# A change to a kernel

A Trainium2 kernel in raw Bass. Each change is traced through the code before it is run; then its result is given, and at the end why.

## The inputs

From the reference program:

~~~python
D_MODEL = 1024
BATCH = 1
SEQ = 256
DEPTH = 1
DEC_BATCH = 8
DEC_SEQ = 4
PAST_LEN = 1024
PAGE_SIZE = 128
ATTN_WIDTH = D_MODEL // 2
SSM_WIDTH = D_MODEL - ATTN_WIDTH
HEAD_DIM = 64
N_HEADS = ATTN_WIDTH // HEAD_DIM
DILATED_GROUPS = ((128, 1), (512, 4), (2048, 16))
MAX_WINDOW = max(w for w, _ in DILATED_GROUPS)
SSM_GROUP = 16
N_SSM_GROUPS = SSM_WIDTH // SSM_GROUP
SSM_STATE = 64
MIX_IN = 3 * ATTN_WIDTH + SSM_WIDTH
N_EXPERTS = 32
TOP_K = 4
D_FF = D_MODEL
SWIGLU_LIMIT = 7.0
SWIGLU_ALPHA = 1.702
MOE_BLOCK = 128
RMS_EPS = 1e-5
NEG_INF = -1e30
kernel_name = "hymba_dilated_s5_moe_step"
~~~

The reference program's inputs, by name, type and shape:

~~~text
x_prompt: float32 [1, 256, 1024]
x_sample: float32 [8, 4, 1024]
cache_k: float32 [1, 8, 1024, 8, 64]
cache_v: float32 [1, 8, 1024, 8, 64]
state_ssm_re: float32 [1, 8, 32, 64]
state_ssm_im: float32 [1, 8, 32, 64]
norm_mix_g: float32 [1, 1024]
w_in: float32 [1, 1024, 2048]
attn_out_norm_g: float32 [1, 512]
ssm_a_re: float32 [1, 32, 64]
ssm_a_im: float32 [1, 32, 64]
ssm_log_dt: float32 [1, 32]
ssm_b_re: float32 [1, 32, 64, 16]
ssm_b_im: float32 [1, 32, 64, 16]
ssm_c_re: float32 [1, 32, 16, 64]
ssm_c_im: float32 [1, 32, 16, 64]
ssm_d: float32 [1, 32, 16]
w_glu: float32 [1, 512, 512]
b_glu: float32 [1, 512]
ssm_out_norm_g: float32 [1, 512]
w_out: float32 [1, 1024, 1024]
norm_ffn_g: float32 [1, 1024]
w_router: float32 [1, 1024, 32]
b_router: float32 [1, 32]
w_moe1: float32 [1, 32, 1024, 2048]
b_moe1: float32 [1, 32, 2048]
w_moe2: float32 [1, 32, 1024, 1024]
b_moe2: float32 [1, 32, 1024]
norm_final_g: float32 [1024]
~~~

## The kernel

This version passes the check below. Parts that the changes do not touch are left out, as marked.

~~~python
from contextlib import ExitStack
import numpy as np
import concourse.bass as bass
from concourse import mybir
# ... lines 5 to 11 stand in the diff
P = 128
D = 1024
J = D // P
SEQ, NB, NSEQ = 256, 8, 4
NS = NB * NSEQ
NTOK = SEQ + NS
TILES = [(0, P), (P, P), (SEQ, NS)]
H, HD = 8, 64
# ... lines 20 to 26 stand in the diff
EPS = 1e-5
ALPHA, LIMIT = 1.702, 7.0
NEG = -1e30
# ... lines 30 to 36 left out
NPIECE = 12
C_ID, C_TRI, C_BP, C_BS, C_IOTA, C_GM = 0, 128, 256, 640, 1472, 1856
# ... lines 39 to 44 left out
def constants():
# ... lines 46 to 56 left out
    for half in range(2):
        at = C_BS + 512 + 160 * half
# ... lines 59 to 65 left out
def decoder_step(nc, I, O):
    with ExitStack() as ctx:
        def sb(name, shape, dt=F32):
            return ctx.enter_context(nc.sbuf_tensor(name, shape, dt))
# ... lines 70 to 78 stand in the diff
        v_cache = kv[:, 2 * 2560:6 * 2560].rearrange("p (s n) -> p s n", s=4)
        w_out = ring[:, 4:6, :].rearrange("p s n -> p (s n)").rearrange("p (j n) -> p j n", j=J)
        con = sb("con", [P, C_ALL])
        ident = con[:, C_ID:C_ID + P]
        tri = con[:, C_TRI:C_TRI + P]
        iota = con[:, C_IOTA:C_IOTA + 384]
        gmask = con[:, C_GM:C_GM + P]
# ... lines 86 to 109 stand in the diff
        prb = tmp[:, 768:1536].rearrange("p (b n) -> p b n", b=2)
        ptb = tmp[:, 1536:2304].rearrange("p (b n) -> p b n", b=2)
        s_s = tmp[:, 768:1440]
        p_s = tmp[:, 1440:2112]
        p_T = tmp[:, 2112:2880]
# ... lines 115 to 135 stand in the diff
        PA_LR, PA_LI, PA_RD, PA_TH, PA_R, PA_C, PA_S, PA_AR, PA_AI, PA_FR, PA_FI = range(11)
        s5 = ring[:, 4:6, :].rearrange("p s n -> p (s n)")
        s5_at = [0]
# ... lines 139 to 158 left out
        st_out = sb("st_out", [P, 4, P])
        wr = sb("wr", [P, J, NEXP])
        vec = sb("vec", [P, 64])
        gmx, dsk, bgl, gat, gss = (vec[:, 0:8], vec[:, 8:12], vec[:, 12:16], vec[:, 16:20], vec[:, 20:24])
        bro = sb("bro", [P, NEXP])
        ones = sb("ones", [P, P])
        kvg = uni[:, 4608:5760]
# ... lines 166 to 173 stand in the diff
        tidx = sb("tidx", [P, 3, 8], U32)
        oh = sb("oh", [P, 3, 2, TOPK, NEXP])
        cnt = sb("cnt", [P, NEXP], I32)
        ps = ctx.enter_context(nc.psum_tensor("ps", [P, 8, 512], F32))
        names = """x con prm win0 win1 wglu wout late gff gfi kload0 kload1 vload0 vload1 vload2 vload3 out ss ms
# ... lines 179 to 190 stand in the diff
        def keys_to(n):
            b, rt = divmod(n, 5)
            return kT4[:, b % 2, :, P * rt:P * rt + P] if rt < 4 else kT1[:, b % 2]
# ... lines 194 to 215 stand in the diff
            with eng.Fori(0, NEXP) as e:
                count = eng.value_load(cnt[0:1, bass.ds(e, 1)], min_val=0, max_val=NTOK)
                with eng.If(count > CAP):
                    with eng.Fori(1, CHUNKS) as c:
                        with eng.If(count > c * CAP):
                            chunk(eng.snap(done, min_val=0, max_val=NEXP * CHUNKS), e, c * CAP, False)
                            eng.reg_add(done, done, 1)
                chunk(eng.snap(done, min_val=0, max_val=NEXP * CHUNKS), e, 0, True)
                eng.reg_add(done, done, 1)
            return eng.snap(done, min_val=0, max_val=NEXP * CHUNKS)
        @block.sync
        def _(sp):
            sp.dma_start(x[:, 0:2, :], I["x_prompt"][0].rearrange("(t p) d -> p t d", p=P)).then_inc(S["x"], 16)
            sp.dma_start(x[0:NS, 2, :], I["x_sample"].rearrange("b t d -> (b t) d")).then_inc(S["x"], 16)
            sp.dma_start(con[:, 0:P], I["con"][:, 0:P]).then_inc(S["con"], 16)
# ... lines 231 to 233 left out
            def late(dst, src):
                sp.dma_start(dst, src).then_inc(S["late"], 16)
# ... lines 236 to 241 left out
            sp.dma_start(con[:, P:], I["con"][:, P:]).then_inc(S["con_rest"], 16)
            for g in range(3):
                sp.dma_start(w_in[:, g, :, :], wv[:, g]).then_inc(S["win1"], 16)
            sp.dma_start(w_glu[:, :, :], I["w_glu"][0].rearrange("(j p) n -> p j n", p=P)).then_inc(S["wglu"], 16)
# ... lines 246 to 257 left out
            def load_values(b):
                if b >= 4:
                    sp.wait_ge(S["pv"], b - 3)
# ... lines 261 to 271 left out
            sp.dma_start(w_out, I["w_out"][0].rearrange("(j p) n -> p j n", p=P)).then_inc(S["wout"], 16)
# ... lines 273 to 275 left out
            for a, nm in enumerate("kv"):
                sp.dma_start(O[nm + "_p"].rearrange("a b (t p) h e -> p (a b t) (h e)", p=P), kv_rows[:, a, 0:2, :]).then_inc(S["out"], 16)
                sp.dma_start(O[nm + "_s"].rearrange("a b t h e -> (a b t) (h e)"), kv_rows[0:NS, a, 2, :]).then_inc(S["out"], 16)
            sp.wait_ge(S["sto"], 1)
            for r, nm in enumerate(("re_p", "im_p")):
                sp.dma_start(O[nm].rearrange("a b (i g) n -> (a b i) (g n)", g=2), st_out[0:NI, r, :]).then_inc(S["out"], 16)
            for r, nm in enumerate(("re_s", "im_s")):
# ... lines 283 to 321 stand in the diff
            sp.wait_ge(S["out"], 16 * 10)
        @block.gpsimd
        def _(pool):
            chain = [0]
            def link(ins):
                chain[0] += 1
                ins.then_inc(S["chain_p"], 1)
                pool.wait_ge(S["chain_p"], chain[0])
# ... lines 330 to 334 left out
            while m < HALF:
# ... lines 336 to 349 left out
                if 2 * m == HALF:
                    ins.then_inc(S["etab_half"], 1)
# ... lines 352 to 382 left out
            for t in range(NSEQ):
# ... lines 384 to 387 left out
                link(tt(tq(3), pr, ai, ALU.mult))
                tt(tq(4), tq(0), tq(1), ALU.subtract)
                link(tt(tq(5), tq(2), tq(3), ALU.add))
# ... lines 391 to 402 stand in the diff
            def link(ins):
                chain[0] += 1
                ins.then_inc(S["chain_a"], 1)
                act.wait_ge(S["chain_a"], chain[0])
            def small(dst, src):
                act.dma_start(dst, src).then_inc(S["prm"], 16)
            A = act.activation
            with nc.allow_non_contiguous_dma(reason="parameters of a few hundred words"):
                act.dma_start(gmx, I["norm_mix_g"][0].rearrange("(p j) -> p j", j=J)).then_inc(S["gmx"], 16)
# ... lines 412 to 422 left out
            act.wait_ge(S["init"], 1)
# ... lines 424 to 427 left out
            A(st[:, 3:6], st[:, 3:6], ACT.Sqrt).then_inc(S["rt"], 1)
            act.wait_ge(S["gmx"], 16)
            for n, j in enumerate(range(1, J, 2)):
                act.wait_ge(S["xT_ps"], j + 1)
                A(accT[:, j, :], ps[:, 4 + j % 4, 0:NTOK], ACT.Copy, scale=gmx[:, j:j + 1]).then_inc(S["xT_a"], 1)
# ... lines 433 to 443 left out
            for c in range(4):
                for g in range(2):
                    rows, at = slice(64 * g, 64 * g + 64), 8 * c + 4 * g
                    ins = A(qz[rows, c, :, at:at + 4], qkvu[rows, c, SEQ:].rearrange("p (b t) -> p b t", t=NSEQ), ACT.Copy)
            ins.then_inc(S["qbd"], 1)
            for n in range(6):
                a, t = divmod(n, 3)
                rows = TILES[t][1]
# ... lines 452 to 507 left out
            A(kvg, kvg, ACT.Sigmoid, scale=G_A).then_inc(S["gel2"], 1)
            for b in range(4):
                act.wait_ge(S["glu_ps"], b + 1)
                A(kvg.rearrange("p (b t) -> p b t", b=4)[:, b, :], ps[:, 4 + b, 0:NTOK], ACT.Sigmoid, bias=bgl[:, b:b + 1]).then_inc(S["glu"], 1)
            act.wait_ge(S["aTs"], 4)
            act.wait_ge(S["sq"], 1)
            A(sqa, aT[:, :, :], ACT.Square).then_inc(S["sqA"], 1)
            act.wait_ge(S["ms2"], 1)
            A(st[:, 36:42], st[:, 36:42], ACT.Sqrt).then_inc(S["rt2"], 1)
            for t, (_, n) in enumerate(TILES):
                act.wait_ge(S["x2"], t + 1)
                A(h[0:n, t, :], x[0:n, t, :], ACT.Square, accum_out=st[0:n, 48 + t:49 + t]).then_inc(S["ss3"], 1)
                act.wait_ge(S["ms3"], t + 1)
                A(st[:, 51 + t:52 + t], st[:, 51 + t:52 + t], ACT.Sqrt).then_inc(S["rt3"], 1)
            for j in range(1, J, 2):
                act.wait_ge(S["hT_ps"], j + 1)
                A(accT[:, j, :], ps[:, j, 0:NTOK], ACT.Copy).then_inc(S["xT_a"], 1)
            for t, (_, n) in enumerate(TILES):
                act.wait_ge(S["rout"], t + 1)
# ... lines 527 to 567 stand in the diff
            ins.then_inc(S["ss4"], 1)
            act.wait_ge(S["ms4"], 1)
            A(st[:, 63:66], st[:, 63:66], ACT.Sqrt).then_inc(S["rt4"], 1)
        @block.vector
        def _(dve):
            chain = [0]
            def link(ins):
                chain[0] += 1
                ins.then_inc(S["chain_v"], 1)
                dve.wait_ge(S["chain_v"], chain[0])
            tt, ts, stt = dve.tensor_tensor, dve.tensor_scalar, dve.scalar_tensor_tensor
# ... lines 579 to 586 stand in the diff
            link(dve.reciprocal(st[:, 6:9], st[:, 3:6]))
            for t, (_, n) in enumerate(TILES):
                ins = ts(xn[0:n, t, :], x[0:n, t, :], st[0:n, 6 + t:7 + t], None, ALU.mult)
            ins.then_inc(S["xn"], 1)
            dve.wait_ge(S["gmx"], 16)
            for j in range(0, J, 2):
                dve.wait_ge(S["xT_ps"], j + 1)
                ts(accT[:, j, :], ps[:, 4 + j % 4, 0:NTOK], gmx[:, j:j + 1], None, ALU.mult).then_inc(S["xT_d"], 1)
# ... lines 595 to 598 left out
            tt(st_out[0:NI, 1, :].rearrange("p (g n) -> p g n", g=2), par[0:NI, P:2 * P].rearrange("p (g n) -> p g n", g=2), dtb, ALU.mult).then_inc(S["rows"], 1)
# ... lines 600 to 609 left out
            ts(two, two, PI_IN, -PI_IN, ALU.min, ALU.max).then_inc(S["red"], 1)
            link(dve.tensor_copy(h0[:, :, :], ps[:, 1, 0:2 * P].rearrange("p (r n) -> p r n", r=2)))
            dve.wait_ge(S["con_rest"], 16)
            gm4 = bc(gmask.unsqueeze(1), [P, 4, P])
            tt(cT[:, 0, :].rearrange("p (b n) -> p b n", b=4), ps[:, 2, :].rearrange("p (b n) -> p b n", b=4), gm4, ALU.mult)
            stt(cT[:, 1, :].rearrange("p (b n) -> p b n", b=4), ps[:, 3, :].rearrange("p (b n) -> p b n", b=4), -1.0, gm4, ALU.mult, ALU.mult).then_inc(S["crev"], 1)
# ... lines 616 to 640 left out
            for g in range(2):
                rows = slice(64 * g, 64 * g + 64)
# ... lines 643 to 732 left out
            def maxima(half):
                dve.wait_ge(S["sc"], 4 * half + 4)
                stt(s_s[:, 0:512], ps[:, 6, :], SCALE, con[:, C_BS:C_BS + 512], ALU.mult, ALU.add)
                at = C_BS + 512 + 160 * half
# ... lines 737 to 753 left out
            dve.wait_ge(S["osel"], 1)
            sel_o = ps[:, 0, 0:2 * P].rearrange("p (a c b g t) -> p a c b g t", a=2, c=4, b=4, g=2)
            for half in range(2):
                for g in range(2):
                    rows = slice(64 * g, 64 * g + 64)
                    dst = aT[rows, :, SEQ + 16 * half:SEQ + 16 * half + 16].rearrange("p c (b t) -> p c b t", t=NSEQ)
                    dve.tensor_copy(dst, sel_o[rows, half, :, :, g, :]).then_inc(S["aTs"], 1)
# ... lines 761 to 776 left out
            tt(yS[:, :, :], yS[:, :, :], bc(gss.unsqueeze(2), [P, 4, NTOK]), ALU.mult).then_inc(S["mix"], 1)
            dve.wait_ge(S["ssq"], 1)
            for t, (_, n) in enumerate(TILES):
                ins = ts(st[0:n, 36 + 2 * t:38 + 2 * t], ps[0:n, 0, 2 * t:2 * t + 2], 1.0 / 512, EPS, ALU.mult, ALU.add)
            ins.then_inc(S["ms2"], 1)
            dve.wait_ge(S["rt2"], 1)
# ... lines 783 to 788 stand in the diff
                stt(xv, ps[0:n, b0 + 2:b0 + 4, :], st[0:n, 43 + 2 * t:44 + 2 * t], xv, ALU.mult, ALU.add).then_inc(S["x2"], 1)
                dve.wait_ge(S["ss3"], t + 1)
                ts(st[:, 51 + t:52 + t], st[:, 48 + t:49 + t], 1.0 / D, EPS, ALU.mult, ALU.add).then_inc(S["ms3"], 1)
                dve.wait_ge(S["rt3"], t + 1)
# ... lines 793 to 795 left out
                stt(h[0:n, t, :], x[0:n, t, :], st[0:n, 54 + t:55 + t], g_row[0:n, :], ALU.mult, ALU.mult).then_inc(S["h"], 1)
            for j in range(0, J, 2):
                dve.wait_ge(S["hT_ps"], j + 1)
                dve.tensor_copy(accT[:, j, :], ps[:, j, 0:NTOK]).then_inc(S["xT_d"], 1)
# ... lines 800 to 802 left out
            for t, (_, n) in enumerate(TILES):
                dve.wait_ge(S["lg"], 3)
                lg, msk, gt, t8 = rt_s[0:n, t, 0, :], rt_s[0:n, t, 1, :], rt_s[0:n, t, 2, :], top[0:n, t, 0:8]
# ... lines 806 to 809 left out
                dve.tensor_copy(top[0:n, t, 16:20], tidx[0:n, t, 0:4]).then_inc(S["rout"], 1)
            for t, (_, n) in enumerate(TILES):
                dve.wait_ge(S["gex"], t + 1)
# ... lines 813 to 815 left out
                link(tt(o1, bc(iota[0:n, 0:NEXP].unsqueeze(1), [n, TOPK, NEXP]), bc(top[0:n, t, 16:20].unsqueeze(2), [n, TOPK, NEXP]), ALU.is_equal))
                link(tt(o2, o1, bc(top[0:n, t, 12:16].unsqueeze(2), [n, TOPK, NEXP]), ALU.mult))
                dve.tensor_reduce(rt_s[0:n, t, 1, :], o1.rearrange("p k e -> p e k"), AX, ALU.add)
                link(dve.tensor_reduce(rt_s[0:n, t, 2, :], o2.rearrange("p k e -> p e k"), AX, ALU.add))
                dve.tensor_copy(gate[0:n, :, t], rt_s[0:n, t, 2, :]).then_inc(S["posm"], 1)
            dve.wait_ge(S["posps"], 1)
# ... lines 822 to 897 stand in the diff
            dve.wait_ge(S["gfi"], 16)
            dve.reciprocal(st[:, 66:69], st[:, 63:66]).then_inc(S["ms4"], 1)
            dve.wait_ge(S["ms4"], 2)
            for t, (_, n) in enumerate(TILES):
                stt(x[0:n, t, :], x[0:n, t, :], st[0:n, 66 + t:67 + t], g_row[0:n, :], ALU.mult, ALU.mult).then_inc(S["yfin"], 1)
        @block.tensor
        def _(pe):
            mm, tp = pe.matmul, pe.transpose
# ... lines 906 to 918 left out
            pe.wait_ge(S["rows"], 1)
# ... lines 920 to 947 left out
            def bu(i):
                rows = slice(32 * (i % 4), 32 * (i % 4) + 32)
# ... lines 950 to 952 left out
                for r in range(2):
                    w = bT[rows, r, P * blk:P * blk + P]
                    at = 64 * (i // 2) + NS * r
# ... lines 956 to 968 left out
            def kv_tokens(n):
                a, t = divmod(n, 3)
                t0, rows = TILES[t]
# ... lines 972 to 992 left out
            def key_tile(n):
# ... lines 994 to 998 left out
                for hp in range(4):
                    at = 512 * (n % 5) + P * hp
# ... lines 1001 to 1005 left out
            def prompt_scores(hh):
                b, hp, rows = hh % 2, hh // 2, slice(64 * (hh % 2), 64 * (hh % 2) + 64)
# ... lines 1008 to 1012 left out
            for hh in range(H + 1):
# ... lines 1014 to 1016 left out
                if hh >= 1:
                    g = hh - 1
                    b, hp, rows = g % 2, g // 2, slice(64 * (g % 2), 64 * (g % 2) + 64)
# ... lines 1020 to 1047 left out
            def scores(b):
                rows = slice(32 * (b % 4), 32 * (b % 4) + 32)
# ... lines 1050 to 1054 left out
                for hp in range(4):
                    first, last = hp == 0, hp == 3
# ... lines 1057 to 1070 left out
            def values(b):
                half, b4 = divmod(b, 4)
# ... lines 1073 to 1078 left out
                mm(dst, p_T[0:NS, 640 + 32 * b4:672 + 32 * b4], kv_rows[0:NS, 1, 2, :], start=False, stop=True,
                   skip_group_check=True).then_inc(S["pv"], 1)
# ... lines 1081 to 1093 left out
            for half in range(2):
                for hp in range(4):
                    own = ident.rearrange("p (b r) -> p b r", b=4)[:, :, 8 * hp:8 * hp + 8]
                    at = P * half + 32 * hp
# ... lines 1098 to 1115 left out
            for t, (t0, n) in enumerate(TILES):
                b0 = 4 * (t % 2)
                if t == 2:
                    pe.wait_ge(S["x2"], 1)
# ... lines 1120 to 1124 left out
                ins.then_inc(S["wo_ps"], 1)
            pe.wait_ge(S["h"], 3)
            for j in range(J):
                for t, (t0, n) in enumerate(TILES):
                    ins = tp(ps[:, j, t0:t0 + n], h[0:n, t, j::J], ident[0:n, 0:n])
                ins.then_inc(S["hT_ps"], 1)
            pe.wait_ge(S["xT_a"], 8)
            pe.wait_ge(S["xT_d"], 8)
            for t, (t0, n) in enumerate(TILES):
                for j in range(J):
                    ins = mm(ps[0:n, 0, 32 * t:32 * t + 32], accT[:, j, t0:t0 + n], wr[:, j, :], start=(j == 0), stop=(j == J - 1))
                ins.then_inc(S["lg"], 1)
            pe.wait_ge(S["posm"], 3)
            for t, (t0, n) in enumerate(TILES):
                for u in range(t + 1):
                    m = TILES[u][1]
                    w = tri[0:m, 0:n] if u == t else ones[0:m, 0:n]
                    mm(ps[0:n, 1, 32 * t:32 * t + 32], w, rt_s[0:m, u, 1, :], start=(u == 0), stop=(u == t))
            for u in range(3):
                m = TILES[u][1]
                ins = mm(ps[:, 1, 96:128], ones[0:m, :], rt_s[0:m, u, 1, :], start=(u == 0), stop=(u == 2))
                if u == 0:
                    ins.then_inc(S["selT_ps"], 1)
            ins.then_inc(S["posps"], 1)
            for t, (t0, n) in enumerate(TILES):
                ins = tp(ps[0:NEXP, 4, t0:t0 + n], rt_s[0:n, t, 2, :], ident[0:n, 0:n])
# ... lines 1151 to 1246 stand in the diff
_OUTS = [("y_p", (1, SEQ, D)), ("y_s", (NB, NSEQ, D)), ("k_p", (1, 1, SEQ, H, HD)), ("v_p", (1, 1, SEQ, H, HD)),
         ("re_p", (1, 1, 32, 64)), ("im_p", (1, 1, 32, 64)), ("k_s", (1, NB, NSEQ, H, HD)), ("v_s", (1, NB, NSEQ, H, HD)),
         ("re_s", (1, NB, 32, 64)), ("im_s", (1, NB, 32, 64))]
# ... lines 1250 to 1255 left out
    arrays, ins, outs = {}, {}, {}
# ... lines 1257 to 1259 left out
        ins[name] = nc.dram_tensor(f"in_{name}_dram", a.shape, _mybir.dt.from_np(a.dtype), kind="ExternalInput").ap()
# ... lines 1261 to 1265 left out
~~~

## The check

Each version is built for the chip and then run in the instruction-level simulator with its race detector on. The run must end, and the outputs must be finite and agree with the reference within bounds. A version can fail by a data race, a semaphore race, a deadlock, NaN or inf, wrong values, a read of memory that it has not written, or a refusal by the build. The simulator fills memory that was never written with NaN and refuses most reads of bytes that still belong to an earlier tile. The race detector takes semaphore waits and drains, with what follows from them, as order. Queue order serves between TensorE's matmuls and transposes, except in the row-tile case below; on another engine it does not order a compute instruction's write after an earlier compute instruction's read, whatever the distance. It also counts as data races, when nothing orders them, two engines on one PSUM bank and 32-partition quadrant, reads included; two matmuls from different row tiles of one tiling mode into one bank and quadrant; and two Pool instructions in which different Q7 cores both read or both write the same 16 partitions, the cores being counted from each operand's start partition. A wait on an engine's compute instruction covers its earlier compute instructions. Most reads of SBUF or PSUM bytes last written under another tensor's name are refused, padding included.

## Change 1, to the kernel above

~~~diff
--- before.py
+++ after.py
@@ -5,7 +5,6 @@
 F32 = mybir.dt.float32
 I32 = mybir.dt.int32
 U32 = mybir.dt.uint32
-FR = mybir.dt.float32r
 ALU = mybir.AluOpType
 ACT = mybir.ActivationFunctionType
 AX = mybir.AxisListType.X
@@ -20,7 +19,8 @@
 SCALE = HD ** -0.5
 PAST = 1024
 NEXP, TOPK, DFF = 32, 4, 1024
-CAP = 128
+CAP = 32
+NQ = D // (P // CAP)
 CHUNKS = -(-NTOK // CAP)
 NI = 16
 HALF = SEQ // 2
@@ -70,9 +70,8 @@
         def sem(name):
             return ctx.enter_context(nc.semaphore(name))
         ring = sb("ring", [P, 6, 4096])
-        ring_at = nc.sbuf_base - 6 * 4096 * 4
         tmp = sb("tmp", [P, 4096])
-        ring_w = ring[:, 0:3, :].rearrange("p s n -> p (s n)").rearrange("p (s n) -> p s n", s=6)
+        ring_w = ring[:, :, :].rearrange("p s n -> p (s n)").rearrange("p (s n) -> p s n", s=NPIECE)
         w_in = ring[:, 0:4, :].rearrange("p s n -> p (s n)").rearrange("p (g j n) -> p g j n", g=4, j=J)
         kv = ring[:, 0:4, :].rearrange("p s n -> p (s n)")
         k_cache = kv[:, 0:2 * 2560].rearrange("p (s n) -> p s n", s=2)
@@ -86,24 +85,28 @@
         x = sb("x", [P, 3, D])
         accT = sb("accT", [P, J, NTOK])
         uni = sb("uni", [P, 9440])
-        uni_at = nc.sbuf_base - 9440 * 4
         qkvu = uni[:, 0:16 * NTOK].rearrange("p (c t) -> p c t", c=16)
         kT4 = uni[:, 4608:8704].rearrange("p (b c n) -> p b c n", b=2, c=4)
         kT1 = kv[:, 6 * 2560:6 * 2560 + 1024].rearrange("p (b c n) -> p b c n", b=2, c=4)
         xn = uni[:, 0:3 * D].rearrange("p (t d) -> p t d", t=3)
         e_tab = uni[:, 4608:8704].rearrange("p (r i t) -> p r i t", r=2, i=NI)
         h = uni[:, 0:3072].rearrange("p (t d) -> p t d", t=3)
-        o = 3072
-        sel = uni[:, o:o + 384].rearrange("p (t s) -> p t s", t=3)
-        selg = uni[:, o + 384:o + 768].rearrange("p (t s) -> p t s", t=3)
-        glu_b = uni[:, o + 768:o + 1280]
-        sig = uni[:, o + 1280:o + 1792]
-        lin = uni[:, o + 1792:o + 2816].rearrange("p (b n) -> p b n", b=2)
-        mid = uni[:, o + 2816:o + 3840].rearrange("p (b n) -> p b n", b=2)
-        posm = uni[:, o + 3840:o + 3936].rearrange("p (e t) -> p e t", e=NEXP)
-        gate = uni[:, o + 3936:o + 4032].rearrange("p (e t) -> p e t", e=NEXP)
-        o += 4032
-        b2_rows = uni[0:NEXP, o:o + D]
+        at = [3072]
+        def moe_buf(n):
+            at[0] += n
+            return uni[:, at[0] - n:at[0]]
+        sel = moe_buf(3 * CAP).rearrange("p (t s) -> p t s", t=3)
+        selg = moe_buf(3 * P).rearrange("p (t q s) -> p t q s", t=3, s=CAP)
+        pick = moe_buf(CAP)
+        xs = moe_buf(NQ)
+        xe = moe_buf(NQ).rearrange("p (m c) -> p m c", c=P)
+        glu_b, sig, lin, mid = (moe_buf(NQ) for _ in range(4))
+        mt = moe_buf(NQ).rearrange("p (m c) -> p m c", c=P)
+        y = moe_buf(512)
+        selT = moe_buf(3 * P)
+        posm = moe_buf(NEXP * 3).rearrange("p (e t) -> p e t", e=NEXP)
+        gate = moe_buf(NEXP * 3).rearrange("p (e t) -> p e t", e=NEXP)
+        b2_rows = uni[0:NEXP, 8128:8128 + D]
         g_row = con[:, C_BP:C_BP + D]
         e_tmp = tmp[:, 0:2048].rearrange("p (a i t) -> p a i t", a=2, i=NI)
         scb = tmp[:, 0:768].rearrange("p (b n) -> p b n", b=2)
@@ -115,21 +118,10 @@
         qz = tmp[:, 2880:3904].rearrange("p (c b n) -> p c b n", c=4, b=NB)
         o_s = [tmp[:, 0:512], tmp[:, 768:1280]]
         kv_rows = sb("kv_rows", [P, 2, 3, 512])
-        b1b = kv_rows[:, :, :, :].rearrange("p a t n -> p (a t n)")[:, 0:2 * DFF]
+        b1_rows = kv_rows[:, :, :, :].rearrange("p a t n -> p (a t n)")[:, 0:2 * DFF]
         yS = sb("yS", [P, 4, NTOK])
-        y_at = nc.sbuf_base - 4 * NTOK * 4
         aT = sb("aT", [P, 4, NTOK])
         w_glu = sb("w_glu", [P, 4, 512])
-        KB = 1024
-        w_hi = nc.alloc_sbuf_tensor_at("w_hi", [P, 4, 2048], FR, offset=ring_at + 48 * KB)
-        w_lo = nc.alloc_sbuf_tensor_at("w_lo", [P, 4, 2048], FR, offset=ring_at + 80 * KB)
-        xe_hi = nc.alloc_sbuf_tensor_at("xe_hi", [P, J, CAP], FR, offset=y_at)
-        xe_lo = nc.alloc_sbuf_tensor_at("xe_lo", [P, J, CAP], FR, offset=y_at + 4 * KB)
-        y_hi = nc.alloc_sbuf_tensor_at("y_hi", [P, D], FR, offset=uni_at + 4 * o)
-        y_lo = nc.alloc_sbuf_tensor_at("y_lo", [P, D], FR, offset=uni_at + 4 * (o + D))
-        selT = nc.alloc_sbuf_tensor_at("selT", [P, NTOK], FR, offset=uni_at + 4 * (o + 2 * D))
-        mt_hi = nc.alloc_sbuf_tensor_at("mt_hi", [P, J, CAP], FR, offset=y_at + 8 * KB)
-        mt_lo = nc.alloc_sbuf_tensor_at("mt_lo", [P, J, CAP], FR, offset=y_at + 12 * KB)
         par = sb("par", [P, 256])
         ld = sb("ld", [P, 4])
         prm = sb("prm", [P, 24, NI])
@@ -166,8 +158,6 @@
         sqa = uni[:, 5760:6912].rearrange("p (b t) -> p b t", b=4)
         sqs = uni[:, 6912:8064].rearrange("p (b t) -> p b t", b=4)
         st = sb("st", [P, 96])
-        mark = sb("mark", [P, 8])
-        gslot = mark[:, 7:8]
         gT = sb("gT", [NEXP, NTOK])
         rt_s = sb("rt_s", [P, 3, 6, NEXP])
         top = sb("top", [P, 3, 32])
@@ -179,12 +169,12 @@
             rt xn rows dt prmT exps red crev xT_ps xT_d xT_a proj proj_ev etab fdone bT_ps bT bu bu_used
             hlo g1 hhi yps bus hs ysps yS_ready kvr_ps kvr qbd s_ps nm ex pn pt_ps pt o_ps aT kt_ps ktA ktD
             nms exs pns pts_ps pts pv aTs sto_ps sto hfin gel1 gel2 gg glu_ps glu sq sqA ssq ms2 rt2 mix
-            wo_ps x2 ss3 ms3 rt3 h hT_ps lg rout posps posm cntr gT_ps gT b2ps acc0 init sel gath xe_hi
-            xe_lo selT_ps selT glin sgm midr mt_ps mt_hi mt_lo y_hi y_lo comb acc chain_a chain_v chain_p
-            swc gex ysv w_hi w_lo_v w_lo_p w_used b1b b2 zero etab_half etab_v qzero gmx con_rest sc osel
-            o_ev fin_ps x3 ss4 ms4 rt4 yfin""".split()
+            wo_ps x2 ss3 ms3 rt3 h hT_ps lg rout posps posm cntr gT_ps gT b2ps acc0 chain_a chain_v chain_p
+            gex ysv b1z b1 b2 etab_half etab_v qzero gmx con_rest sc osel o_ev x3 ss4 ms4 rt4 yfin
+            sel selg pick gath xs xeT_ps xe hid glin sgm swc midr selT_ps selT mt_ps mt out_ps y comb acc
+            w_used w_last init""".split()
         S = {n: sem("s_" + n) for n in names}
-        s_w = [sem(f"s_w{k}") for k in range(6)]
+        s_w = [sem(f"s_w{k}") for k in range(NPIECE)]
         NPRM = 11
         def bc(ap, shape):
             return ap.broadcast_to(shape)
@@ -194,22 +184,10 @@
         block = ctx.enter_context(nc.Block())
         def piece(e, k):
             if k < 8:
-                src = I["w_moe1"][0, bass.ds(e, 1), :, :].rearrange("a (p j) (g b n) -> (a p) j b g n", j=J, g=2, b=2)
-                j, b = 2 * (k % 4), 1 - k // 4
-                return ring_w[:, k % 6, :].rearrange("p (j g n) -> p j g n", j=2, g=2), src[:, j:j + 2, b]
-            src = I["w_moe2"][0, bass.ds(e, 1), :, :].rearrange("a (m q) n -> q (a m) n", q=P)
-            return ring_w[:, k % 6, :].rearrange("p (m n) -> p m n", m=2), src[:, (2 * k - 12) % J:(2 * k - 12) % J + 2, :]
-        LO_P = [1, 4, 7, 10]
-        LO_V = [k for k in range(NPIECE) if k not in LO_P]
-        def wait_low(eng, n, k):
-            name, own = ("w_lo_p", LO_P) if k in LO_P else ("w_lo_v", LO_V)
-            eng.wait_ge(S[name], n * len(own) + (len(own) + own.index(k) + 1))
-        def wait_low_before(eng, n, k):
-            if k >= 6:
-                wait_low(eng, n, k - 6)
-            else:
-                name, own = ("w_lo_p", LO_P) if k + 6 in LO_P else ("w_lo_v", LO_V)
-                eng.wait_ge(S[name], n * len(own) + (own.index(k + 6) + 1))
+                src = I["w_moe1"][0, bass.ds(e, 1), :, :].rearrange("a (q c m) n -> (a c) q m n", q=4, m=2)
+                return ring_w[:, k, :], src[:, k // 2, k % 2]
+            src = I["w_moe2"][0, bass.ds(e, 1), :, :].rearrange("a (q c m) n -> (a c) q (m n)", q=4, m=2)
+            return ring_w[:, k, :], src[:, k - 8]
         def run_experts(eng, chunk):
             done = eng.alloc_register()
             eng.reg_mov(done, 0)
@@ -283,39 +261,24 @@
                 sp.dma_start(O[nm].rearrange("a b (i g) n -> (a b i) (g n)", g=2), st_out[:, 2 + r, :]).then_inc(S["out"], 16)
             sp.wait_ge(S["pv"], NB)
             sp.dma_start(g_row, I["norm_ffn_g"].broadcast_to([P, D])).then_inc(S["gff"], 16)
-            for k in range(6):
+            for k in range(8):
                 sp.dma_start(*piece(0, k)).then_inc(s_w[k], 16)
+            sp.wait_ge(S["b1z"], 1)
+            sp.dma_start(b1_rows[0:NEXP, :], I["b_moe1"][0]).then_inc(S["b1"], 16)
             sp.wait_ge(S["ssq"], 1)
             sp.dma_start(b2_rows, I["b_moe2"][0]).then_inc(S["b2"], 16)
+            sp.wait_ge(S["wo_ps"], 3)
+            for k in range(8, NPIECE):
+                sp.dma_start(*piece(0, k)).then_inc(s_w[k], 16)
             sp.wait_ge(S["h"], 3)
             sp.dma_start(g_row, I["norm_final_g"].rearrange("(a d) -> a d", a=1).broadcast_to([P, D])).then_inc(S["gfi"], 16)
-            sp.wait_ge(S["cntr"], 1)
-            sp.wait_ge(S["out"], 16 * 8)
-            following = sp.alloc_register()
-            sp.reg_mov(following, 0)
-            own_reg = sp.alloc_register()
-            def load(n, e, own, k):
-                wait_low_before(sp, n, k)
-                sp.dma_start(*piece(own if k in (4, 10) else e, k)).then_inc(s_w[k % 6], 16)
-            def weights(n, e, first, last):
-                sp.wait_ge(S["midr"], n * 2 + 1)
-                sp.dma_start(b1b, I["b_moe1"][0, bass.ds(e, 1), :].broadcast_to([P, 2 * DFF])).then_inc(S["b1b"], 16)
-                sp.reg_mov(own_reg, e)
-                own = sp.snap(own_reg, min_val=0, max_val=NEXP - 1)
-                for k in range(6, 12):
-                    load(n, e, own, k)
-                def ahead(e):
-                    sp.reg_mov(own_reg, e)
-                    own = sp.snap(own_reg, min_val=0, max_val=NEXP - 1)
-                    for k in range(6):
-                        load(n + 1, e, own, k)
-                if last:
-                    sp.reg_add(following, following, 1)
-                    with sp.If(e < NEXP - 1):
-                        ahead(sp.snap(following, min_val=0, max_val=NEXP - 1))
-                else:
-                    ahead(e)
-            run_experts(sp, weights)
+            with sp.Fori(0, NEXP - 1) as e:
+                for k in range(NPIECE):
+                    if k < NPIECE - 1:
+                        sp.wait_ge(S["w_used"], e * (NPIECE - 1) + (k + 1))
+                    else:
+                        sp.wait_ge(S["w_last"], e + 1)
+                    sp.dma_start(*piece(e + 1, k)).then_inc(s_w[k], 16)
             sp.wait_ge(S["yfin"], 3)
             sp.dma_start(O["y_p"][0].rearrange("(t p) d -> p t d", p=P), x[:, 0:2, :]).then_inc(S["out"], 16)
             sp.dma_start(O["y_s"].rearrange("b t d -> (b t) d"), x[0:NS, 2, :]).then_inc(S["out"], 16)
@@ -391,12 +354,9 @@
                 tt(hv[:, 0, :, :, t], tq(4), buv[:, 0, :, :, t], ALU.add)
                 link(tt(hv[:, 1, :, :, t], tq(5), buv[:, 1, :, :, t], ALU.add))
             pool.tensor_copy(sf[:, :, :].rearrange("p r (b i) -> p r i b", b=NB), hv[:, :, :, :, NSEQ - 1]).then_inc(S["hs"], 1)
-            def low_parts(n, e, first, last):
-                for k in LO_P:
-                    pool.wait_ge(S["w_hi"], n * NPIECE + (k + 1))
-                    tt(w_lo[:, k % 4, :], ring_w[:, k % 6, :], w_hi[:, k % 4, :].bitcast(F32), ALU.subtract).then_inc(S["w_lo_p"], 1)
-            pool.wait_ge(S["cntr"], 1)
-            run_experts(pool, low_parts)
+            pool.wait_ge(S["out"], 16 * 8)
+            pool.wait_ge(S["pv"], NB)
+            pool.memset(b1_rows, 0.0).then_inc(S["b1z"], 1)
         @block.scalar
         def _(act):
             chain = [0]
@@ -527,41 +487,22 @@
                 A(top[0:n, t, 12:16], top[0:n, t, 8:12], ACT.Exp, accum_out=top[0:n, t, 20:21]).then_inc(S["gex"], 1)
             act.wait_ge(S["gT_ps"], 1)
             A(gT[:, :], ps[0:NEXP, 4, 0:NTOK], ACT.Copy).then_inc(S["gT"], 1)
-            for j in range(J):
-                act.wait_ge(S["b2ps"], j + 1)
-                A(accT[:, j, :], ps[:, 2 + j % 2, 0:NTOK], ACT.Copy).then_inc(S["acc0"], 1)
-            def rows_out(n):
-                act.wait_ge(S["w_used"], n * NPIECE + 4)
-                act.wait_ge(S["selT"], n + 1)
-                A(y_hi[:, :].rearrange("p (a n) -> p a n", a=2), ps[:, 6:8, :], ACT.Copy, scale=gslot).then_inc(S["y_hi"], 1)
             def act_pass(n, e, first, last):
-                def high(*ks):
-                    for k in ks:
-                        act.wait_ge(s_w[k % 6], n * 32 + 16 * (k // 6 + 1))
-                        act.wait_ge(S["w_used"], n * NPIECE + (k + 1))
-                        A(w_hi[:, k % 4, :], ring_w[:, k % 6, :], ACT.Copy).then_inc(S["w_hi"], 1)
-                def mid_high(b):
-                    act.wait_ge(S["mt_ps"], n * 2 + (b + 1))
-                    A(mt_hi[:, 4 * b:4 * b + 4, :], ps[:, 4 + b, :].rearrange("p (m s) -> p m s", m=4), ACT.Copy).then_inc(S["mt_hi"], 1)
-                def sigmoid(b):
-                    act.wait_ge(S["glin"], n * 2 + (b + 1))
-                    A(sig, glu_b, ACT.Sigmoid, scale=ALPHA).then_inc(S["sgm"], 1)
-                high(0, 1)
-                rows_out(n)
-                for a in range(2):
-                    act.wait_ge(S["gath"], n * 2 + (a + 1))
-                    A(xe_hi[:, 4 * a:4 * a + 4, :], ps[:, 4 + a, :].rearrange("p (j s) -> p j s", j=4), ACT.Copy).then_inc(S["xe_hi"], 1)
-                high(2, 3, 4, 5, 6, 7)
-                sigmoid(0)
-                high(8, 9)
-                mid_high(0)
-                high(10, 11)
-                sigmoid(1)
-                mid_high(1)
+                act.wait_ge(S["gath"], n + 1)
+                A(xs, ps[:, 0, 0:NQ], ACT.Copy).then_inc(S["xs"], 1)
+                act.wait_ge(S["xeT_ps"], n + 1)
+                A(xe, ps[:, 1, 0:NQ].rearrange("p (m c) -> p m c", c=P), ACT.Copy).then_inc(S["xe"], 1)
+                act.wait_ge(S["glin"], n + 1)
+                A(sig, glu_b, ACT.Sigmoid, scale=ALPHA).then_inc(S["sgm"], 1)
+                act.wait_ge(S["selT_ps"], n + 1)
+                A(selT[:, 0:NTOK], ps[:, 5, 0:NTOK], ACT.Copy).then_inc(S["selT"], 1)
+                act.wait_ge(S["out_ps"], n + 1)
+                ins = A(y[:, 0:256], ps[:, 4, 0:256], ACT.Copy)
+                if last:
+                    ins.then_inc(S["w_last"], 1)
+                A(y[:, 256:512], ps[:, 4, 256:512], ACT.Copy).then_inc(S["y"], 1)
             act.wait_ge(S["cntr"], 1)
-            act.wait_ge(S["selT"], 1)
-            total = run_experts(act, act_pass)
-            rows_out(total)
+            run_experts(act, act_pass)
             for t, (_, n) in enumerate(TILES):
                 act.wait_ge(S["x3"], t + 1)
                 ins = A(h[0:n, t, :], x[0:n, t, :], ACT.Square, accum_out=st[0:n, 60 + t:61 + t])
@@ -579,8 +520,6 @@
             dve.memset(ones[:, :], 1.0)
             dve.memset(xb[:, :, :], 0.0)
             dve.memset(st[:, :], 1.0).then_inc(S["init"], 1)
-            for c, (what, count) in enumerate((("w_lo_v", len(LO_V)), ("w_lo_p", len(LO_P)), ("w_used", 4), ("midr", 1), ("acc", 1))):
-                dve.memset(mark[:, c:c + 1], 1.0).then_inc(S[what], count)
             dve.wait_ge(S["ss"], 1)
             ts(st[:, 3:6], st[:, 0:3], 1.0 / D, EPS, ALU.mult, ALU.add).then_inc(S["ms"], 1)
             dve.wait_ge(S["rt"], 1)
@@ -783,6 +722,8 @@
             link(dve.reciprocal(st[:, 42:48], st[:, 36:42]))
             for t, (_, n) in enumerate(TILES):
                 dve.wait_ge(S["wo_ps"], t + 1)
+                if t == 0:
+                    link(dve.memset(h[:, 2, :], 0.0))
                 b0 = 4 * (t % 2)
                 xv = x[0:n, t, :].rearrange("p (a n) -> p a n", a=2)
                 link(stt(xv, ps[0:n, b0:b0 + 2, :], st[0:n, 42 + 2 * t:43 + 2 * t], xv, ALU.mult, ALU.add))
@@ -822,76 +763,45 @@
             for t, (_, n) in enumerate(TILES):
                 link(stt(rt_s[0:n, t, 3, :], ps[0:n, 1, 32 * t:32 * t + 32], 1.0, rt_s[0:n, t, 1, :], ALU.add, ALU.mult))
                 link(ts(posm[0:n, :, t], rt_s[0:n, t, 3, :], -1.0, None, ALU.add))
-            dve.memset(gslot, 0.0)
             dve.tensor_copy(cnt[:, :], ps[:, 1, 96:128]).then_inc(S["cntr"], 1)
-            def add_back(n):
-                dve.wait_ge(S["acc0"], J)
-                for q in range(J // 2):
-                    dve.wait_ge(S["comb"], n * (J // 2) + (q + 1))
-                    b, pair = 2 * (q % 2), accT[:, 2 * q:2 * q + 2, :]
-                    tt(pair, pair, ps[:, b:b + 2, 0:NTOK], ALU.add).then_inc(S["acc"], 1)
-            def rows_low(n):
-                dve.wait_ge(S["y_hi"], n + 1)
-                stt(y_lo[:, :].rearrange("p (a n) -> p a n", a=2), ps[:, 6:8, :], gslot, y_hi[:, :].bitcast(F32).rearrange("p (a n) -> p a n", a=2),
-                    ALU.mult, ALU.subtract).then_inc(S["y_lo"], 1)
+            def rows(t):
+                return x[0:TILES[t][1], t, :].rearrange("p (a n) -> p a n", a=2)
+            for t, (_, n) in enumerate(TILES):
+                b0 = 6 if t == 1 else 2
+                dve.wait_ge(S["b2ps"], t + 1)
+                tt(rows(t), rows(t), ps[0:n, b0:b0 + 2, :], ALU.add).then_inc(S["acc0"], 1)
+            dve.memset(y, 0.0).then_inc(S["y"], 1)
+            dve.memset(selT, 0.0).then_inc(S["selT"], 1)
+            dve.wait_ge(S["acc0"], 3)
+            dve.memset(xs, 0.0).then_inc(S["acc"], 1)
+            def add_back(n, t):
+                dve.wait_ge(S["comb"], n * 3 + (t + 1))
+                return tt(rows(t), rows(t), ps[0:TILES[t][1], 6:8, :], ALU.add)
             def dve_pass(n, e, first, last):
-                def low(*ks):
-                    for k in ks:
-                        dve.wait_ge(S["w_hi"], n * NPIECE + (k + 1))
-                        tt(w_lo[:, k % 4, :], ring_w[:, k % 6, :], w_hi[:, k % 4, :].bitcast(F32), ALU.subtract).then_inc(S["w_lo_v"], 1)
-                def mid_low(b):
-                    dve.wait_ge(S["mt_hi"], n * 2 + (b + 1))
-                    tt(mt_lo[:, 4 * b:4 * b + 4, :], ps[:, 4 + b, :].rearrange("p (m s) -> p m s", m=4), mt_hi[:, 4 * b:4 * b + 4, :].bitcast(F32),
-                       ALU.subtract).then_inc(S["mt_lo"], 1)
-                def swiglu(b):
-                    dve.wait_ge(S["w_used"], n * NPIECE + (4 + 4 * (b + 1)))
-                    tt(glu_b, ps[:, 2 * b, :], b1b[:, 512 - 512 * b:1024 - 512 * b], ALU.add)
-                    tt(lin[:, b], ps[:, 2 * b + 1, :], b1b[:, DFF + 512 - 512 * b:DFF + 1024 - 512 * b], ALU.add).then_inc(S["swc"], 1)
-                    dve.wait_ge(S["swc"], n * 4 + (1 + 2 * b))
-                    ts(glu_b, glu_b, LIMIT, None, ALU.min).then_inc(S["glin"], 1)
-                    ts(lin[:, b], lin[:, b], LIMIT, -LIMIT, ALU.min, ALU.max)
-                    dve.wait_ge(S["sgm"], n * 2 + (b + 1))
-                    tt(sig, sig, glu_b, ALU.mult).then_inc(S["swc"], 1)
-                    dve.wait_ge(S["swc"], n * 4 + (2 + 2 * b))
-                    stt(mid[:, b], lin[:, b], 1.0, sig, ALU.add, ALU.mult).then_inc(S["midr"], 1)
-                dve.wait_ge(S["selT"], n + 1)
                 ib = bc(iota[:, bass.ds(first, CAP)].unsqueeze(1), [P, 3, CAP])
                 pb = bc(posm[:, bass.ds(e, 1), :].rearrange("p e t -> p (e t)").unsqueeze(2), [P, 3, CAP])
+                tt(sel, ib, pb, ALU.is_equal).then_inc(S["sel"], 1)
+                dve.tensor_copy(pick, bc(ident[:, bass.ds(e, 1)], [P, CAP])).then_inc(S["pick"], 1)
+                dve.wait_ge(S["sel"], n + 1)
                 gb = bc(gate[:, bass.ds(e, 1), :].rearrange("p e t -> p (e t)").unsqueeze(2), [P, 3, CAP])
-                tt(sel, ib, pb, ALU.is_equal).then_inc(S["sel"], 1)
-                low(0)
-                rows_low(n)
-                for a in range(2):
-                    dve.wait_ge(S["xe_hi"], n * 2 + (a + 1))
-                    tt(xe_lo[:, 4 * a:4 * a + 4, :], ps[:, 4 + a, :].rearrange("p (j s) -> p j s", j=4), xe_hi[:, 4 * a:4 * a + 4, :].bitcast(F32),
-                       ALU.subtract).then_inc(S["xe_lo"], 1)
-                dve.wait_ge(S["sel"], n * 2 + 1)
-                tt(selg, sel, gb, ALU.mult).then_inc(S["sel"], 1)
-                low(2, 3, 5, 6)
-                dve.wait_ge(S["b1b"], n * 16 + 16)
-                swiglu(0)
-                low(8)
-                low(9)
-                mid_low(0)
-                swiglu(1)
-                low(11)
-                mid_low(1)
-                add_back(n)
-                dve.wait_ge(S["selT_ps"], n + 2)
-                dve.tensor_reduce(gslot, ps[:, 4, 0:NTOK], AX, ALU.add)
-                ts(selT[:, :], ps[:, 4, 0:NTOK], 0.0, None, ALU.is_gt).then_inc(S["selT"], 1)
+                for q in range(P // CAP):
+                    ins = tt(selg[:, :, q, :], sel, gb, ALU.mult)
+                ins.then_inc(S["selg"], 1)
+                for t in range(3):
+                    add_back(n, t).then_inc(S["acc"], 1)
+                dve.wait_ge(S["hid"], n + 1)
+                ts(glu_b, ps[:, 2, 0:NQ], LIMIT, None, ALU.min).then_inc(S["glin"], 1)
+                ts(lin, ps[:, 2, NQ:2 * NQ], LIMIT, -LIMIT, ALU.min, ALU.max)
+                dve.wait_ge(S["sgm"], n + 1)
+                tt(sig, sig, glu_b, ALU.mult).then_inc(S["swc"], 1)
+                dve.wait_ge(S["swc"], n + 1)
+                stt(mid, lin, 1.0, sig, ALU.add, ALU.mult).then_inc(S["midr"], 1)
+                dve.wait_ge(S["mt_ps"], n + 1)
+                dve.tensor_copy(mt, ps[:, 3, 0:NQ].rearrange("p (m c) -> p m c", c=P)).then_inc(S["mt"], 1)
             dve.wait_ge(S["cntr"], 1)
-            dve.memset(ps[:, 6:8, :], 0.0).then_inc(S["zero"], 1)
-            dve.wait_ge(S["zero"], 1)
-            dve.tensor_copy(selT[:, :], ps[:, 6, 0:NTOK]).then_inc(S["selT"], 1)
             total = run_experts(dve, dve_pass)
-            rows_low(total)
-            add_back(total)
-            for t, (_, n) in enumerate(TILES):
-                dve.wait_ge(S["fin_ps"], t + 1)
-                xv = x[0:n, t, :].rearrange("p (a n) -> p a n", a=2)
-                b0 = 2 * t
-                tt(xv, xv, ps[0:n, b0:b0 + 2, :], ALU.add).then_inc(S["x3"], 1)
+            for t in range(3):
+                add_back(total, t).then_inc(S["x3"], 1)
             dve.wait_ge(S["ss4"], 1)
             ts(st[:, 63:66], st[:, 60:63], 1.0 / D, EPS, ALU.mult, ALU.add).then_inc(S["ms4"], 1)
             dve.wait_ge(S["rt4"], 1)
@@ -1151,96 +1061,88 @@
             ins.then_inc(S["gT_ps"], 1)
             pe.wait_ge(S["gT"], 1)
             pe.wait_ge(S["b2"], 16)
-            for j in range(J):
-                if j >= 2:
-                    pe.wait_ge(S["acc0"], j - 1)
-                mm(ps[:, 2 + j % 2, 0:NTOK], b2_rows[:, P * j:P * j + P], gT[:, :], start=True, stop=True).then_inc(S["b2ps"], 1)
+            for t, (t0, n) in enumerate(TILES):
+                b0 = 6 if t == 1 else 2
+                if t == 2:
+                    pe.wait_ge(S["acc0"], 1)
+                for c in range(2):
+                    ins = mm(ps[0:n, b0 + c, :], gT[:, t0:t0 + n], b2_rows[:, 512 * c:512 * c + 512], start=True, stop=True)
+                ins.then_inc(S["b2ps"], 1)
             pe.wait_ge(S["cntr"], 1)
-            pe.wait_ge(S["acc0"], J)
-            def sum_back(n, half):
-                pe.wait_ge(S["y_lo"], n + 1)
-                pe.wait_ge(S["selT"], n + 1)
-                for j in range(4 * half, 4 * half + 4):
-                    if j % 2 == 0 and j >= 4:
-                        pe.wait_ge(S["acc"], n * (J // 2) + j // 2)
-                    mm(ps[:, j % 4, 0:NTOK], y_hi[:, P * j:P * j + P], selT[:, :], start=True, stop=False)
-                    ins = mm(ps[:, j % 4, 0:NTOK], y_lo[:, P * j:P * j + P], selT[:, :], start=False, stop=True)
-                    if j % 2:
-                        ins.then_inc(S["comb"], 1)
+            pe.wait_ge(S["b1"], 16)
+            def quarter(q):
+                return slice(CAP * q, CAP * q + CAP)
+            def sum_back(n, t):
+                if t == 0:
+                    pe.wait_ge(S["y"], n + 1)
+                    pe.wait_ge(S["selT"], n + 1)
+                pe.wait_ge(S["acc"], n * 3 + (t + 1))
+                for c in range(2):
+                    rows = slice(64 * c, 64 * c + 64)
+                    ins = mm(ps[:, 6 + c, :], selT[rows, P * t:P * t + P], y[rows, :], start=True, stop=True)
+                ins.then_inc(S["comb"], 1)
             def pe_pass(n, e, first, last):
-                def three(out, x_hi, x_lo, w, start, stop):
-                    for c, o in enumerate(out):
-                        mm(o, x_hi, w[0][c], start=start, stop=False)
-                    for c, o in enumerate(out):
-                        mm(o, x_hi, w[1][c], start=False, stop=False)
-                    for c, o in enumerate(out):
-                        ins = mm(o, x_lo, w[0][c], start=False, stop=stop)
+                def columns(rows, q):
+                    return rows.rearrange("p (g n) -> p g n", g=2)[:, :, NQ * q:NQ * q + NQ]
+                def hidden(q):
+                    return ps[quarter(q), 2, :].rearrange("p (g n) -> p g n", g=2)
+                def first_product(k):
+                    pe.wait_ge(s_w[k], e * 16 + 16)
+                    for q in range(4):
+                        ins = mm(hidden(q), xe[:, k % 2, quarter(k // 2)], columns(ring_w[:, k, :], q), start=False, stop=(k == 7),
+                                 skip_group_check=True)
                     return ins
-                def first_product(k):
-                    wait_low(pe, n, k)
-                    b = k // 4
-                    for jj in range(2):
-                        j = 2 * (k % 4) + jj
-                        w = [[t[:, k % 4, 1024 * jj + 512 * g:1024 * jj + 512 * g + 512] for g in range(2)] for t in (w_hi, w_lo)]
-                        ins = three([ps[:, 2 * b + g, :] for g in range(2)], xe_hi[:, j, :], xe_lo[:, j, :], w, j == 0, j == J - 1)
-                    ins.then_inc(S["w_used"], 1)
-                def mid_transposed(b):
-                    pe.wait_ge(S["midr"], n * 2 + (b + 2))
-                    for m in range(4):
-                        op = mm if m == 0 else tp
-                        ins = op(ps[:, 4 + b, CAP * m:CAP * m + CAP], mid[:, b, P * m:P * m + P], ident)
-                    ins.then_inc(S["mt_ps"], 1)
                 def second_product(k):
-                    wait_low(pe, n, k)
-                    for mm_ in range(2):
-                        m = 2 * (k - 8) + mm_
-                        w = [[t[:, k % 4, 1024 * mm_ + 512 * c:1024 * mm_ + 512 * c + 512] for c in range(2)] for t in (w_hi, w_lo)]
-                        ins = three([ps[:, 6 + c, :] for c in range(2)], mt_hi[:, m, :], mt_lo[:, m, :], w, m == 0, m == J - 1)
-                    ins.then_inc(S["w_used"], 1)
-                pe.wait_ge(S["selT"], n + 1)
-                pe.wait_ge(S["sel"], n * 2 + 1)
-                for a in range(2):
-                    for j in range(4 * a, 4 * a + 4):
-                        for t, (t0, k) in enumerate(TILES):
-                            ins = mm(ps[:, 4 + a, CAP * (j % 4):CAP * (j % 4) + CAP], h[0:k, t, j::J], sel[0:k, t, :], start=(t == 0), stop=(t == 2))
-                    ins.then_inc(S["gath"], 1)
-                pe.wait_ge(S["xe_lo"], n * 2 + 1)
-                pe.wait_ge(S["acc"], n * (J // 2) + 1)
-                first_product(0)
-                first_product(1)
-                pe.wait_ge(S["xe_lo"], n * 2 + 2)
-                first_product(2)
-                first_product(3)
-                first_product(4)
-                first_product(5)
-                first_product(6)
-                mid_transposed(0)
-                first_product(7)
-                pe.wait_ge(S["mt_lo"], n * 2 + 1)
-                pe.wait_ge(S["y_lo"], n + 1)
-                second_product(8)
-                second_product(9)
-                mid_transposed(1)
+                    pe.wait_ge(s_w[k], e * 16 + 16)
+                    for m in range(2):
+                        for c in range(2):
+                            at = D * m + 512 * c
+                            ins = mm(ps[quarter(2 * c + m), 4, :], mt[:, m, quarter(k - 8)], ring_w[:, k, at:at + 512], start=(k == 8), stop=(k == 11),
+                                     skip_group_check=True)
+                    return ins
+                pe.wait_ge(S["sel"], n + 1)
+                for t in range(3):
+                    for q in range(4):
+                        ins = mm(ps[quarter(q), 0, 0:NQ], sel[:, t, :], h[:, t, NQ * q:NQ * q + NQ], start=(t == 0), stop=(t == 2), skip_group_check=True)
+                ins.then_inc(S["gath"], 1)
                 sum_back(n, 0)
-                pe.wait_ge(S["sel"], n * 2 + 2)
-                for t, (t0, k) in enumerate(TILES):
-                    op = mm if t == 0 else tp
-                    ins = op(ps[:, 4, t0:t0 + k], selg[0:k, t, :], ident[0:k, 0:k])
+                pe.wait_ge(S["xs"], n + 1)
+                for m in range(2):
+                    ins = tp(ps[:, 1, P * m:P * m + P], xs[:, m::2], ident)
+                ins.then_inc(S["xeT_ps"], 1)
+                pe.wait_ge(S["pick"], n + 1)
+                for q in range(4):
+                    mm(hidden(q), pick, columns(b1_rows, q), start=True, stop=False, skip_group_check=True)
+                pe.wait_ge(S["xe"], n + 1)
+                for k in range(8):
+                    ins = first_product(k)
+                    if k == 7:
+                        ins.then_inc(S["hid"], 1)
+                    elif last:
+                        ins.then_inc(S["w_used"], 1)
+                    if k in (3, 5):
+                        sum_back(n, k // 2)
+                pe.wait_ge(S["selg"], n + 1)
+                for t in range(3):
+                    ins = tp(ps[:, 5, P * t:P * t + P], selg[:, t, :, :].rearrange("p q s -> p (q s)"), ident)
+                    if last and t == 0:
+                        ins.then_inc(S["w_used"], 1)
                 ins.then_inc(S["selT_ps"], 1)
-                pe.wait_ge(S["mt_lo"], n * 2 + 2)
-                second_product(10)
-                sum_back(n, 1)
-                second_product(11)
-            pe.wait_ge(S["zero"], 1)
+                pe.wait_ge(S["midr"], n + 1)
+                for m in range(2):
+                    ins = tp(ps[:, 3, P * m:P * m + P], mid[:, m::2], ident)
+                ins.then_inc(S["mt_ps"], 1)
+                pe.wait_ge(S["mt"], n + 1)
+                for k in range(8, NPIECE):
+                    ins = second_product(k)
+                    if k == NPIECE - 1:
+                        ins.then_inc(S["out_ps"], 1)
+                    elif last:
+                        ins.then_inc(S["w_used"], 1)
+            pe.wait_ge(S["acc0"], 3)
             total = run_experts(pe, pe_pass)
-            pe.wait_ge(S["acc"], total * (J // 2) + 1)
-            sum_back(total, 0)
-            sum_back(total, 1)
-            pe.wait_ge(S["acc"], total * (J // 2) + (J // 2 + 1))
-            for t, (t0, n) in enumerate(TILES):
-                for j in range(J):
-                    ins = tp(ps[0:n, 2 * t + j // 4, P * (j % 4):P * (j % 4) + P], accT[:, j, t0:t0 + n], ident)
-                ins.then_inc(S["fin_ps"], 1)
+            for t in range(3):
+                sum_back(total, t)
 _INS = """x_prompt x_sample cache_k cache_v state_ssm_re state_ssm_im norm_mix_g w_in attn_out_norm_g
     ssm_a_re ssm_a_im ssm_log_dt ssm_b_re ssm_b_im ssm_c_re ssm_c_im ssm_d w_glu b_glu ssm_out_norm_g
     w_out norm_ffn_g w_router b_router w_moe1 b_moe1 w_moe2 b_moe2 norm_final_g""".split()
~~~

### Trace

1. Hunks in order.
- Constants: `FR` goes; `CAP = 32`, `NQ = 256`; `CHUNKS` becomes 9.
- Ring: 12 pieces of 2048 words over all six slots.
- `uni`: `moe_buf` lays out `sel`, `selg`, `pick`, `xs`, `xe`, `glu_b`, `sig`, `lin`, `mid`, `mt`, `y`, `selT`, `posm`, `gate`; `b2_rows` at 8128.
- `b1_rows` replaces `b1b`; hi/lo tensors, `mark` and `gslot` go.
- Semaphores: a new list, 12 `s_w`, new `piece`.
- SP: initial loads, then a 31-trip reload loop on `w_used` and `w_last`.
- Pool: low parts replaced by a `b1_rows` memset.
- ACT: new `act_pass`. DVE: `mark` memsets removed, `h[:, 2, :]` zeroed, new base add, `add_back` and pass.
- PE: new bias product, `sum_back` and pass; banks 0 to 7.

2. Layout of `uni`: 3072 + 96 + 384 + 32 + 256 + 256 puts `glu_b` at 4096. Four of 256 end at 5120, `mt` ends at 5376, `y` at 5888, `selT` at 6272, `posm` at 6368, `gate` at 6464. `b2_rows` ends at 9152, below 9440. No overlap.

3. Ring overwrites. Pieces 0 to 7 cover words 0 to 16383, which include `kT1` at 15360 to 16383. SP waits `S["pv"]` for NB first, and a wait on a PE instruction covers earlier PE reads. Pieces 8 to 11 cover `w_out`, and SP waits `wo_ps` 3. Closed.

4. Do rows 32 to 127 of tile 2 hold bad data? The gather reads `sel[:, t, :]` and `h[:, t, ...]` with all 128 rows. `link(dve.memset(h[:, 2, :], 0.0))` zeroes `h` before `x2` lets ACT write. For `posm` and `gate`, 6272 to 6463 lies inside `sqa` (5760 to 6911), written on all partitions by the ACT Square under the same tensor. Those values are finite; `is_equal` makes 0 or 1 against zero rows of `h`. The transposed extra columns fall outside `selT[:, 0:NTOK]`, and columns 288 to 383 stay zero by the memset. Closed.

5. Arithmetic of the first product. `piece` puts row 256q + 2c + m at partition c of piece k = 2q + m. `xs` holds slot s of quarter q at partition 32q + s with column 2c + m, and the transpose of `xs[:, m::2]` gives `xe[c, m, 32q + s]`. `xe[:, k % 2, quarter(k // 2)]` matches piece k. The bias uses a one-hot `pick` row e over `b1_rows`, whose rows past 31 are zero; `start=True` per quadrant, then accumulation to k = 7. Zero regions are per bank and quadrant by the Trainium skill's PSUM page, so four quarters in bank 2 do not clear each other.

6. Second product. `ps[quarter(2 * c + m), 4, :]` keeps the m halves apart; rows 64c to 64c + 63 hold both, and `selT` repeats the gates per quarter, so a K = 64 product adds them. `sum_back` sends rows 0-63 to bank 6 and rows 64-127 to bank 7: different row tiles, different banks. Correct.

7. Reload counts. In a last pass `w_used` rises at k = 0 to 6 (7), at transpose t = 0 (8), and at k = 8, 9, 10 (11), equal to `NPIECE - 1`. SP waits `e * 11 + k + 1`; piece 7 needs 8, which follows product 7. Piece 11 needs `w_last`, after `out_ps`. Expert 1 needs `s_w` at 32, given by the second load. Non-last chunks do not count. Closed.

8. Bank and buffer reuse. Bank 0 is read by ACT before `xs`, awaited by PE; bank 1 before `xe`; bank 2 before `midr`; bank 3 before `mt`; banks 4 and 5 before the next `y` and `selT` waits. DVE rewrites `sel`, `selg`, `pick` only after `mt_ps` of the pass before, which covers PE's earlier reads. ACT rewrites `selT` after `selT_ps`, which follows `sum_back(n, 2)` at k = 5. No open pair.

9. Base output add: t = 0 and 2 use banks 2 and 3, with `acc0` 1 between them; t = 1 uses 6 and 7. PE waits `acc0` 3 before the passes. Closed.

10. Setup waits. Pool waits for 128 on `out`, the eight DMAs SP has issued by then, and for `pv`; its `b1z` frees SP for the bias load, and `b1` reaches 16. No cycle.

11. The `acc` count. It starts with `dve.memset(xs, 0.0).then_inc(S["acc"], 1)`: 1. PE waits `n * 3 + (t + 1)`.
 - Pass 0, t = 0: needs 1, holds. `comb` becomes 1, `add_back(0, 0).then_inc(S["acc"], 1)` gives 2. t = 1 needs 2; then 3. t = 2 needs 3; then 4.
 - Pass 1: t = 0 needs 4, and the pass ends at 7.
 - Middle pass 17: needs 52, 53, 54; enters with 1 + 51 = 52, ends at 55.
 - After `total` passes: 1 + 3 total.

12. The tail. PE runs `sum_back(total, t)` for t = 0, 1, 2. For t = 0, `y` and `selT` stand at total + 1 (one memset and one ACT increment per pass), and `acc` needs 3 total + 1, which holds. `comb` reaches 3 total + 1. DVE runs `add_back(total, t).then_inc(S["x3"], 1)`: the increment goes to `x3`, not `acc`. For t = 1 PE waits for `acc` at 3 total + 2.

13. Can anything else raise `acc`? The printed incrementers are the `xs` memset and the adds within passes. The old initial increment went with `mark`. The passing version's last wait, `total * 4 + 5`, equalled its own printed total, one plus four per add-back including the tail; nothing there points to a hidden contributor. `x3` does not stand in for it.

14. The cycle: PE never issues t = 1, so `comb` stays at 3 total + 1. DVE waits at `add_back(total, 1)` for 3 total + 2. ACT gets `x3` 1 and stops at 2. SP stops at `yfin` 3. With total = 32 as the smallest case, `acc` is 97 and the wait is 98.

15. Weighing: the data paths of the passes and their reuse orders close. The missing `acc` increments in the final add-back stop the kernel on every schedule and for any routing. No race, illegal operand or bad read was found that would be met sooner. The forecast is a hang at the end of the expert section.

Verdict before the run: it deadlocks (chance of passing: 3 in 100).

### Result

The version failed with a data race.

~~~text
PsumBankConflict: PSUM bank conflict (core 0): Activation READ(ps) and the earlier PE WRITE(ps) both use PSUM bank 5, partitions 0-31, and nothing orders them: the earlier instruction is PE instruction #923 and engine Activation is only synchronized with PE instructions through #920.
Prior Instruction I-3172 :  PE Matmult out=[dt.float32@ps_set+2816:[[4096, 128], [1, 128]]] in=[dt.float32@con_set:[[1984, 128], [1, 128]], dt.float32@uni_set+3424:[[9440, 128], [1, 128]]] start_tensor_calc=True stop_tensor_calc=True is_transpose=True tile_size=(128, 128) tile_position=(0, 0)  update:S[s_selT_ps]++1
Current Instruction I-921 : ACT Activation wait:S[s_selT_ps]>=R[Activation_tmp_912] out=[dt.float32@uni_set+5888:[[9440, 128], [1, 288]]] in=[dt.float32@ps_set+2560:[[4096, 128], [1, 288]], 0, 1, 0] func=ActivationFunctionType.Copy  update:S[s_selT]++1
~~~

## Trying a fix

The message names ACT's read of `ps` bank 5, the copy into `selT`, and PE #923, the third `selg` transpose, which raises `selT_ps`. The routing code already raises `selT_ps` once, at `if u == 0`. The old pass waited for n + 2; the change's ACT line waits for n + 1, which the previous pass or the routing meets. Only `glin`, after `hid`, orders ACT behind PE, through #920; the transposes #921 to #923 stay open. The wait must count n + 2. Raising it spares the routing line, on which left-out code might rest. Steps 11 to 14 also found a count slip in the tail: the adds raise `x3`, while `sum_back(total, 1)` waits for `acc`. PE should wait for `x3` there, since it marks the same bank reads.

~~~diff
--- before.py
+++ after.py
@@ -495,5 +495,5 @@
                 act.wait_ge(S["glin"], n + 1)
                 A(sig, glu_b, ACT.Sigmoid, scale=ALPHA).then_inc(S["sgm"], 1)
-                act.wait_ge(S["selT_ps"], n + 1)
+                act.wait_ge(S["selT_ps"], n + 2)
                 A(selT[:, 0:NTOK], ps[:, 5, 0:NTOK], ACT.Copy).then_inc(S["selT"], 1)
                 act.wait_ge(S["out_ps"], n + 1)
@@ -1073,9 +1073,12 @@
             def quarter(q):
                 return slice(CAP * q, CAP * q + CAP)
-            def sum_back(n, t):
+            def sum_back(n, t, tail=False):
                 if t == 0:
                     pe.wait_ge(S["y"], n + 1)
                     pe.wait_ge(S["selT"], n + 1)
-                pe.wait_ge(S["acc"], n * 3 + (t + 1))
+                if tail and t > 0:
+                    pe.wait_ge(S["x3"], t)
+                else:
+                    pe.wait_ge(S["acc"], n * 3 + (t + 1))
                 for c in range(2):
                     rows = slice(64 * c, 64 * c + 64)
@@ -1143,5 +1146,5 @@
             total = run_experts(pe, pe_pass)
             for t in range(3):
-                sum_back(total, t)
+                sum_back(total, t, True)
 _INS = """x_prompt x_sample cache_k cache_v state_ssm_re state_ssm_im norm_mix_g w_in attn_out_norm_g
     ssm_a_re ssm_a_im ssm_log_dt ssm_b_re ssm_b_im ssm_c_re ssm_c_im ssm_d w_glu b_glu ssm_out_norm_g
~~~

In pass n the routing and n + 1 passes give exactly n + 2, so ACT waits for #923's counterpart and cannot stall. In the tail `acc` meets 3 total + 1 for t = 0; `x3` at 1 and 2 then frees banks 6 and 7 for the later products. `x3` rises in DVE order, so ACT's waits on it stay sound. The remaining risk is a second race in later passes or wrong values that the stop in the first pass hid. Chance of passing: 84 in 100.

The patched version passed the check.

The patched version passed, so the race on bank 5 is gone and the kernel ends; it was not run on a chip. The `n + 2` wait cures the race, and PE's wait on `x3` cures the tail. No part of the change is given up. No run tested either hunk alone, and none showed the hang. Dropping the routing increment and keeping `n + 1` would also fit the printed lines; left-out ones were not seen.

## Why change 1 failed

The deciding count comes from the code: a wait for at least a count is met by whichever increments come first, so setup increments belong in the threshold. Before the change DVE's wait allowed for the early one. The bank rule comes from the check and the Trainium skill's PSUM page. A chip could be harmed too: ACT can copy a stale or partly written bank 5 into `selT`, and that page says a TensorE write colliding with a ScalarE read raises an error and mostly gives wrong data.

The trace in hindsight. Step 8 went wrong. Its order of bank 5 by the next `selT` wait holds for the next pass's transposes after ACT's read. But it also said that ACT rewrites `selT` after `selT_ps`, assuming that this wait meant the current pass's transposes, and so "No open pair" was false. It never counted `selT_ps` from its first increment, as step 11 did for `acc`. The rewrite of `selT` is in fact kept behind `sum_back(n, 2)` by `glin` through `hid`, not by `selT_ps`.

The `acc` arithmetic of steps 11 to 14 holds. That hang was not run, since the race was reported first. The patched version does not have it: in the tail PE waits for `x3` at 1 and 2 in place of `acc`. Step 15 wrongly said that the reuse orders close and that no race would be met sooner.

To carry over. When a rewrite keeps a semaphore's name but moves its waits, count its increments from the start of the kernel, untouched setup code included, and compare each new threshold with the one removed.
